# A change to a kernel

A Trainium2 kernel in Tile. Each change is traced through the code before it is run; then its result is given, and at the end why.

## The inputs

From the reference program:

~~~python
D_MODEL = 2048
BATCH = 1
SEQ = 256
DEPTH = 1
CHUNK = 64
LEFT_CHUNKS = 8
BAND = (LEFT_CHUNKS + 1) * CHUNK
MEM_LEN = 256
A_HEADS = 16
A_HEAD_DIM = 64
A_WIDTH = A_HEADS * A_HEAD_DIM
MAX_REL = 128
B_HEADS = 16
QK_NOPE = 128
QK_ROPE = 64
V_HEAD = 128
Q_LORA = 512
KV_LORA = 512
ROPE_THETA = 10000.0
B_WIDTH = B_HEADS * V_HEAD
Q_BLOCK = 128
X_HEADS = 4
X_HEAD_DIM = D_MODEL // X_HEADS
D_FF = 5504
N_BRANCH = 2
IN_SPLITS = (A_WIDTH, 2 * A_WIDTH, 3 * A_WIDTH, 3 * A_WIDTH + Q_LORA,
             3 * A_WIDTH + Q_LORA + KV_LORA + QK_ROPE)
IN_COLS = 3 * A_WIDTH + Q_LORA + KV_LORA + QK_ROPE + N_BRANCH * D_MODEL
ALPHA = (2.0 * DEPTH) ** 0.25
BETA = (8.0 * DEPTH) ** -0.25
LN_EPS = 1e-5
RMS_EPS = 1e-6
NEG_INF = -1e30
kernel_name = 'hybrid_chunked_mla_macaron_deepnorm'
~~~

The reference program's inputs, by name, type and shape:

~~~text
x: float32 [1, 256, 2048]
mem: float32 [1, 256, 2048]
ffn1_w_in: float32 [1, 2048, 11008]
ffn1_w_out: float32 [1, 5504, 2048]
ln_ffn1_g: float32 [1, 2048]
ln_ffn1_b: float32 [1, 2048]
w_in: float32 [1, 2048, 8256]
gate_bias: float32 [1, 4096]
rel_bias: float32 [1, 16, 257]
q_a_norm: float32 [1, 512]
w_q_b: float32 [1, 512, 3072]
kv_a_norm: float32 [1, 512]
w_kv_b: float32 [1, 512, 4096]
w_o_a: float32 [1, 1024, 2048]
w_o_b: float32 [1, 2048, 2048]
w_out: float32 [1, 2048, 2048]
ln_mix_g: float32 [1, 2048]
ln_mix_b: float32 [1, 2048]
mem_ln_g: float32 [1, 2048]
mem_ln_b: float32 [1, 2048]
w_xq: float32 [1, 2048, 2048]
w_xkv: float32 [1, 2048, 4096]
w_xo: float32 [1, 2048, 2048]
ln_x_g: float32 [1, 2048]
ln_x_b: float32 [1, 2048]
ffn2_w_in: float32 [1, 2048, 11008]
ffn2_w_out: float32 [1, 5504, 2048]
ln_ffn2_g: float32 [1, 2048]
ln_ffn2_b: float32 [1, 2048]
~~~

## The kernel

This version passes the check below. Parts that the changes do not touch are left out, as marked.

~~~python
import math
from contextlib import ExitStack, nullcontext
import concourse.bass as bass
import concourse.tile as tile
from concourse import mybir
from concourse.masks import make_identity
from concourse._compat import with_exitstack
F32 = mybir.dt.float32
F32R = mybir.dt.float32r
I32 = mybir.dt.int32
AF = mybir.ActivationFunctionType
ALU = mybir.AluOpType
AX = mybir.AxisListType
PSUM = bass.MemoryType.PSUM
P = 128
S = 256
D = 2048
KT = D // P
# ... lines 19 to 22 left out
B_HEADS, NOPE, ROPE, V_DIM = 16, 128, 64, 128
X_HEADS, X_DIM = 4, 512
LORA = 512
MAX_REL = 128
ALPHA = 2.0 ** 0.25
LN_EPS = 1e-5
RMS_EPS = 1e-6
NEG = -1e30
MAGIC = 0x5F3759DF
# ... lines 32 to 37 stand in the diff
    ("ln_ffn1_g", KT), ("ln_ffn1_b", KT), ("ln_mix_g", KT), ("ln_mix_b", KT),
    ("mem_ln_g", KT), ("mem_ln_b", KT), ("ln_x_g", KT), ("ln_x_b", KT),
    ("gate_bias", 2 * KT), ("q_a_norm", 4), ("kv_a_norm", 4),
):
    VEC[_name] = (_n, _w)
# ... lines 43 to 45 left out
class Act:
    def __init__(self, blocks):
        self.blocks = blocks
    def both(self, kt):
        return self.blocks[kt // 4][:, kt % 4, :, :].rearrange("p a s -> p (a s)")
    def at(self, half, kt):
        return self.blocks[kt // 4][:, kt % 4, half, :]
    def blk(self, half, kt0, n):
        assert kt0 // 4 == (kt0 + n - 1) // 4
        return self.blocks[kt0 // 4][:, kt0 % 4:kt0 % 4 + n, half, :]
class Kernel:
# ... lines 57 to 64 left out
        self.blocks = pool("blocks")
# ... lines 66 to 76 left out
    def block(self, tag, shape=(P, 8, S), dt=F32):
        return self.blocks.tile(list(shape), dt, tag=tag, name=self.name(tag))
    def act(self, tags):
        return Act([self.block(g, (P, 4, 2, S), F32R) for g in tags])
    def w2(self, shape=(P, 512), dt=F32):
        return self.work.tile(list(shape), dt, tag="w2", bufs=5, name=self.name("w2"))
# ... lines 83 to 86 left out
    def mm_tile(self):
        return self.ps_mm.tile([P, 512], F32, tag="mm", name=self.name("mm"))
    def at_tile(self):
        return self.ps_at.tile([P, 512], F32, tag="at", name=self.name("at"))
    def vec(self, name, j):
        return self.vecs[:, VEC[name][0] + j:VEC[name][0] + j + 1]
    def add(self, fn, *weights, held=0, prio=0):
        self.items.append((fn, weights, held, prio))
    def prio(self, offset):
        return self.tc.high_priority(offset=offset) if offset else nullcontext()
    def collect(self, build, *args):
        kept, self.items = self.items, []
        build(*args)
        got, self.items = self.items, kept
        return got
    def weave(self, main, side, prio=SOON):
        for i in range(len(main) + 1):
            for f in side.get(i, ()):
                self.add(f, prio=prio, held=main[i][2] if i < len(main) else 0)
            if i < len(main):
                self.items.append(main[i])
    def run(self):
        queue = [w if isinstance(w, tuple) else (w, None) for _, ws, _, _ in self.items for w in ws]
        ready, nxt, live = [], 0, 0
        def slots(w):
            return 0 if w[1] else -(-w[0].shape[1] // 1024)
        def load(ap, tags):
            n = ap.shape[1]
# ... lines 115 to 121 stand in the diff
                hi, lo = [x[:, c:c + 1024] for x in blk] if tags else self.unit()
                self.nc.scalar.copy(hi[:, :m], raw[:, c:c + m])
                with self.tc.issue_after(self.chain.ins) if self.chain is not None else nullcontext():
# ... lines 125 to 135 stand in the diff
            units = [u for _ in ws for u in ready.pop(0)]
            live -= sum(slots(queue[done + i]) for i in range(len(ws)))
            done = need
            with self.prio(prio):
                fn(units) if ws else fn()
    def split(self, src, hi, lo):
        self.nc.scalar.copy(hi, src)
        self.nc.vector.tensor_tensor(lo, src, hi.bitcast(F32), ALU.subtract)
    def mm_feat(self, ps, w, cols, x, kts):
# ... lines 145 to 151 stand in the diff
                )
    def mm_wide(self, ps, w, x, n=KT):
        for kt in range(n):
# ... lines 155 to 161 stand in the diff
            self.nc.scalar.copy(t, ps[:, S:])
            self.nc.vector.tensor_tensor(t if out is None else out, t, ps[:, :S], ALU.add)
        else:
            self.nc.scalar.mul(t, ps[:, S:], scale)
            self.nc.vector.scalar_tensor_tensor(t if out is None else out, ps[:, :S], scale, t, ALU.mult, ALU.add)
        return t
    def mm_tok(self, ps, tt, w, x, kts, start, stop):
        n = len(kts)
# ... lines 170 to 176 stand in the diff
    def rsqrt(self, v, y, a):
        nc = self.nc
        nc.vector.tensor_scalar(y.bitcast(I32), v.bitcast(I32), -0.5, float(MAGIC), ALU.mult, ALU.add)
        nc.vector.tensor_scalar(v, v, -0.5, None, ALU.mult)
        for _ in range(3):
            if v.shape[1] == 1:
                nc.vector.tensor_scalar(a, y, y, v, ALU.mult, ALU.mult)
                nc.vector.tensor_scalar(y, a, 1.5, y, ALU.add, ALU.mult)
            else:
                nc.vector.tensor_tensor(a, y, y, ALU.mult)
                nc.vector.tensor_tensor(a, a, v, ALU.mult)
                nc.vector.scalar_tensor_tensor(y, a, 1.5, y, ALU.add, ALU.mult)
    def ln_begin(self):
        return self.small.tile([P, 4, 6], F32, tag="bn", name=self.name("bn"))
    def ln_piece(self, st, h, n):
        self.nc.vector.bn_stats(st[:, n, :], h[:, n * 512:(n + 1) * 512])
    def ln_scale(self, st):
        nc = self.nc
        mv, v, y, a = self.sm("mv", 2), self.sm("v", 1), self.sm("y", 1), self.sm("a", 1)
        nc.vector.bn_aggr(mv, st)
        nc.vector.tensor_scalar(v, mv[:, 1:2], LN_EPS, None, ALU.add)
        self.rsqrt(v, y, a)
        nb = self.sm("nb", 1)
        self.chain = nc.vector.scalar_tensor_tensor(nb, mv[:, 0:1], -1.0, y, ALU.mult, ALU.mult)
        return mv[:, 0:1], y, nb
    def ln_T(self, h, mr, tt, ln, xT, qs=range(4)):
        nc = self.nc
        mean, r, nb = mr
        for q in qs:
            hs = h[:, q * 512:(q + 1) * 512]
            if q % 2 == 0:
                nc.vector.tensor_scalar(hs, hs, mean, r, ALU.subtract, ALU.mult)
# ... lines 209 to 217 stand in the diff
                g, b = self.vec(ln + "_g", kt), self.vec(ln + "_b", kt)
                src = ps[:, j * P:(j + 1) * P]
                if j % 2 == 0:
                    nc.scalar.activation(v[:, j, :], src, AF.Identity, bias=b, scale=g)
                else:
                    nc.vector.tensor_scalar(v[:, j, :], src, g, b, ALU.mult, ALU.add)
            hi, lo = (xT.blk(s, 4 * q, 4)[:, :, tt * P:(tt + 1) * P] for s in (0, 1))
            self.split(v, hi, lo)
    def ln_steps(self, ln, st, x):
        def steps(tt):
            e = {}
            def scale():
                e["mr"] = self.ln_scale(st[tt])
            def quarters(qs):
                def fn():
                    if tt == 0 and qs[0] == 0:
                        x["T"] = self.act(["T0", "T1", "T2", "T3"])
                    self.ln_T(self.h[tt], e["mr"], tt, ln, x["T"], qs)
                return fn
            return [scale], [quarters((0, 1))], [quarters((2, 3))]
        return steps
    def gb_apply(self, i, h):
        nc = self.nc
        for q in range(4):
            cs = slice(q * 512, (q + 1) * 512)
            g, b = self.w2(), self.w2()
            nc.gpsimd.dma_start(g, self.t["gb"][i, 0:1, cs].to_broadcast([P, 512]))
            nc.gpsimd.dma_start(b, self.t["gb"][i, 1:2, cs].to_broadcast([P, 512]))
            for tt in range(2):
                hs = h[tt][:, cs]
                nc.vector.tensor_tensor(hs, hs, g, ALU.mult)
                nc.vector.tensor_tensor(hs, hs, b, ALU.add)
    def setup(self):
        nc, t = self.nc, self.t
        self.ones = self.const.tile([P, P], F32, name="ones")
# ... lines 253 to 256 left out
        self.ident = self.const.tile([P, P], F32, name="ident")
# ... lines 258 to 266 left out
    def start(self):
        nc, t = self.nc, self.t
        xT = self.act(["T0", "T1", "T2", "T3"])
        warm = self.at_tile()
        for _ in range(WARM):
            nc.tensor.matmul(warm[:, :P], self.ones, self.ones, start=True, stop=True)
        ps = [self.mm_tile() for _ in range(4)]
        xr = self.block("H0", (P, KT // 2, S)), self.block("H1", (P, KT // 2, S))
        for q in range(4):
            v = xr[q // 2][:, q % 2 * 4:q % 2 * 4 + 4, :]
            raw = self.raw_tile()
            w = raw.rearrange("p (c k) -> p c k", c=4)
            src = t["ffn1_w_in"][0:2, :, :, q * 512:(q + 1) * 512].rearrange("f g p k -> p (f g) k")
# ... lines 280 to 293 left out
            for c in range(4):
                for j in range(4):
                    kt, col = 4 * q + j, c % 2 * 512 + j * P
                    w = [x[:, col:col + P] for x in hi[c // 2]]
                    nc.tensor.matmul(ps[c], w[0], xT.both(kt), start=(kt == 0), stop=False)
                    nc.tensor.matmul(ps[c][:, :S], w[1], xT.at(0, kt), start=False, stop=(kt == KT - 1))
        return xT, ps
    def load_rest(self):
        nc, t = self.nc, self.t
        with self.tc.issue_after(self.last_load.ins):
            for tt in range(2):
                nc.sync.dma_start(self.h[tt], t["x"][tt])
            nc.sync.dma_start(self.vecs, t["vecs"])
            nc.sync.dma_start(self.rope, t["rope"])
    def raw_tile(self):
        return self.wraw.tile([P, 2048], F32, tag="raw", name=self.name("raw"))
# ... lines 310 to 325 stand in the diff
            for f in range(nf):
                if first is not None and half == 0 and f == 6:
                    self.add(self.load_rest)
# ... lines 329 to 348 stand in the diff
            with self.prio(SOON if n == 3 and st is not None else 0):
                finish_(tt, n, ps)
        def finish_(tt, n, ps):
            hs = h[tt][:, n * 512:(n + 1) * 512]
            if scale:
                nc.vector.scalar_tensor_tensor(hs, hs, ALPHA, ps, ALU.mult, ALU.add)
            else:
                nc.vector.tensor_tensor(hs, hs, ps, ALU.add)
            if st is not None:
                if n == 0:
                    st[tt] = self.ln_begin()
                self.ln_piece(st[tt], h[tt], n)
        kept = {}
        def part(n, tts, i, ps, tags=None, held=0, keep=False, again=False):
            grp = groups[i]
            def fn(w=None):
                if keep:
                    kept[i] = w
                w = kept.pop(i) if again else w
                for tt in tts:
                    if i == 0:
                        ps[tt] = self.mm_tile()
                    self.mm_tok(ps[tt], tt, w, x(), grp, i == 0, i == len(groups) - 1)
# ... lines 372 to 374 left out
            k = k0 + grp[0]
            ap = t[wname][n, :, k * 512:(k + len(grp)) * 512]
            self.add(fn, *(() if again else ((ap, tags),)), held=held)
        last = len(groups) - 4
        for n in range(4):
            ps = {}
# ... lines 381 to 392 stand in the diff
        src = s if src is None else src
        n = len(spans)
        m, r = self.sm("sm_m", 2), self.sm("sm_r", 2)
        for i, (a, b) in enumerate(spans):
            nc.vector.tensor_reduce(m[:, i:i + 1], src[:, a:b], AX.X, ALU.max)
        nc.vector.tensor_scalar(m, m, -scale, None, ALU.mult)
        for i, (a, b) in enumerate(spans):
            nc.scalar.activation(s[:, a:b], src[:, a:b], AF.Exp, bias=m[:, i:i + 1], scale=scale,
                                 accum_out=r[:, i:i + 1])
# ... lines 402 to 411 stand in the diff
    def mixer(self, xT, st, steps):
        nc, t = self.nc, self.t
        SPANS = ((0, P), (P, 3 * P))
        e = self.__dict__
        va, kept = {}, {}
        def val(n, tts, g, ps, tags=None, held=0, keep=False, again=False):
            def fn(w=None):
                if keep:
                    kept[g] = w
                w = kept.pop(g) if again else w
                for tt in tts:
                    if g == 0:
                        ps[tt] = self.mm_tile()
# ... lines 425 to 438 stand in the diff
        for g in range(4):
            val(1, (0, 1), g, ps1)
        self.add(lambda: self.gb_apply(0, self.h), prio=LATE)
        def lat(which, j):
            def fn(w):
                if which == 0 and j == 0:
                    self.lat = self.block("X2")
                ps = self.mm_tile()
                self.mm_wide(ps, w, xT())
                self.total(ps, self.lat[:, 4 * which + j, :])
            self.add(fn, t["w_lat"][4 * which + j])
        def rms(which):
            def fn():
                if which == 0:
                    self.sq = self.block("X3")
# ... lines 454 to 458 left out
                for j in range(4):
                    nc.tensor.matmul(ps[:, :S], self.ones, sq[:, j, :], start=(j == 0), stop=(j == 3))
                v, y, a = self.w1(), self.w1(), self.w1()
                nc.vector.tensor_scalar(v, ps[:, :S], 1.0 / LORA, RMS_EPS, ALU.mult, ALU.add)
                self.rsqrt(v, y, a)
                for j in range(4):
                    nc.vector.scalar_tensor_tensor(
                        l[:, j, :], l[:, j, :], self.vec(("q_a_norm", "kv_a_norm")[which], j), y,
                        ALU.mult, ALU.mult)
                self.split(l, self.c.blk(0, 4 * which, 4), self.c.blk(1, 4 * which, 4))
            self.add(fn)
        for j in range(4):
            lat(0, j)
        for j in range(4):
# ... lines 473 to 479 stand in the diff
            a, b = self.total(ps), self.w1()
            swap(b, a)
            nc.vector.tensor_tensor(self.krope, a, self.rope[:, 0, :], ALU.mult)
            nc.vector.tensor_tensor(b, b, self.rope[:, 1, :], ALU.mult)
            nc.vector.tensor_tensor(self.krope, self.krope, b, ALU.add)
        self.add(kpe, t["w_lat"][8])
        qk, sc, pt = {}, {}, {}
        oA = {}
        def a_proj(i):
            def one(k):
                def fn(w):
                    ps = self.mm_tile()
                    self.mm_wide(ps, w, xT())
                    qk[i, k] = self.total(ps)
# ... lines 494 to 504 left out
        def a_scores(i):
            def fn():
                for j in range(2):
                    bias = self.w2((P, 3 * P))
# ... lines 509 to 520 left out
            def fn():
                for j in range(2):
                    pt[i, j] = self.transpose_p(sc.pop((i, j)), (0, P, 2 * P))
# ... lines 524 to 528 left out
            def fn():
                if i == 0:
                    oA["t"] = self.act(["H4", "H5"])
                ps = self.at_tile()
                for j in range(2):
                    c = (2 * i + j) * A_DIM
                    pv(ps[64 * j:64 * j + 64], lambda kt: va["t"][:, kt, c:c + A_DIM], pt.pop((i, j)))
                self.split(ps[:, :S], oA["t"].at(0, i), oA["t"].at(1, i))
# ... lines 537 to 539 left out
            def fn(w, g=g):
                if g == 0:
                    self.rt = self.block("X2")
                for j in range(4):
                    ps = self.mm_tile()
                    self.mm_feat(ps[:, :S], w, [(j // 2, j % 2 * 512 + k * P) for k in range(4)], self.c, range(4))
                    (nc.scalar.copy if j % 2 else nc.vector.tensor_copy)(self.rt[:, 4 * g + j, :], ps[:, :S])
# ... lines 547 to 571 left out
        def b_proj(h):
# ... lines 573 to 581 left out
            def fn(w):
                for k in range(2):
                    ps = self.mm_tile()
                    self.mm_feat(ps[:, :S], w, [(0, k * 512 + j * P) for j in range(4)], self.c,
                                 range(4 * k, 4 * k + 4))
                    v = self.w1()
                    (nc.scalar.copy if k == 0 else nc.vector.tensor_copy)(v, ps[:, :S])
                    bq[h, k] = v
            self.add(fn, t["w_nope"][h])
        def b_scores(h):
            def fn():
                rows = slice(64 * (h % 2), 64 * (h % 2) + 64)
                ps = scores([(bq.pop((h, 0)), bq.pop((h, 1))),
                             (self.rt[rows, h // 2, :], self.krope[rows])], CAUSAL)
                s = self.w2()
                with self.prio(NEAR):
                    nc.vector.scalar_tensor_tensor(s[:, :3 * P], ps[:, :3 * P], float((NOPE + ROPE) ** -0.5),
                                                   self.mask, ALU.mult, ALU.add)
                    self.softmax(s, SPANS)
                bsc[h] = s
            self.add(fn)
        def b_trans(h):
            def fn():
                bpt[h] = self.transpose_p(bsc.pop(h), (0, P, 2 * P))
            self.add(fn)
        def b_out(h):
            def fn():
                if h == 0:
                    oB["t"] = self.act(["H0", "H1", "H2", "H3"])
                ps = self.at_tile()
                pv(ps, lambda kt: bv["t"][:, h // 4 % 2, kt, h % 4 * P:h % 4 * P + P], bpt.pop(h))
# ... lines 613 to 625 stand in the diff
        for m in range(KT):
            for k in range(2):
                def gate(w, m=m, k=k):
                    ps = self.mm_tile()
                    self.mm_wide(ps, w, xT())
                    g = self.total(ps)
                    nc.scalar.activation(g, g, AF.Sigmoid, bias=self.vec("gate_bias", k * KT + m))
                    gt[k] = g
                self.add(gate, t["w_gate"][k * KT + m])
            def ya(w, m=m):
                if m == 0:
                    mix["t"] = self.act(["X0", "X1", "X2", "X3"])
                ps = self.mm_tile()
                self.mm_wide(ps, w, oA["t"], 8)
                nc.vector.tensor_tensor(gt[0], gt[0], self.total(ps), ALU.mult)
            def yb(w, m=m):
                ps = self.mm_tile()
                self.mm_wide(ps, w, oB["t"])
                nc.vector.tensor_tensor(gt[1], gt[1], self.total(ps), ALU.mult)
                nc.vector.tensor_tensor(gt[1], gt[1], gt[0], ALU.add)
                self.split(gt[1], mix["t"].at(0, m), mix["t"].at(1, m))
# ... lines 647 to 682 stand in the diff
                if n == 0 and g == 0:
                    e["v"] = [self.block(f"X{tt}", (P, D)) for tt in range(2)]
                for tt in range(2):
                    if g == 0:
                        ps[tt] = self.mm_tile()
                    self.mm_tok(ps[tt], tt, w, e["mT"], range(4 * g, 4 * g + 4), g == 0, g == 3)
                if g == 3:
                    nc.scalar.copy(e["v"][0][:, n * 512:(n + 1) * 512], ps[0])
                    nc.vector.tensor_copy(e["v"][1][:, n * 512:(n + 1) * 512], ps[1])
            self.add(fn, t["w_xv"][n, :, g * 2048:(g + 1) * 2048])
        def all_items():
            for j in range(KT):
                key(j)
            for n in range(4):
                ps = {}
                for g in range(4):
                    val(n, g, ps)
        a, b = steps(0), steps(1)
        self.weave(self.collect(all_items), {
            0: a[0] + b[0], 2: a[1], 4: a[2], 6: b[1], 8: b[2]}, prio=0)
# ... lines 703 to 745 stand in the diff
            if h + 1 < X_HEADS:
                proj(h + 1)
            if h > 0:
                trans(h - 1)
            if h < X_HEADS:
# ... lines 751 to 757 stand in the diff
        def load():
            e["gb"] = [self.block(f"T{j}", (P, D)) for j in range(2)]
            for j in range(2):
                nc.gpsimd.dma_start(e["gb"][j], t["gb"][3, j:j + 1, :].to_broadcast([P, D]))
        def steps(tt):
            def fn():
                mean, r, _ = self.ln_scale(st[tt])
                g, b = e["gb"]
                for q in range(4):
                    cs = slice(q * 512, (q + 1) * 512)
                    hs = h[tt][:, cs]
                    nc.vector.scalar_tensor_tensor(hs, hs, mean, g[:, cs], ALU.subtract, ALU.mult)
                    nc.vector.scalar_tensor_tensor(hs, hs, r, b[:, cs], ALU.mult, ALU.add)
                    (nc.sync if q % 2 else nc.scalar).dma_start(self.out[0, tt * P:(tt + 1) * P, cs], hs)
            return [fn], [], []
        return load, steps
    def build(self):
        self.setup()
        xT0, ps0 = self.start()
        x = {"T": xT0}
# ... lines 778 to 793 stand in the diff
@with_exitstack
def kernel_body(ctx: ExitStack, tc: tile.TileContext, t, out):
    Kernel(ctx, tc, t, out).build()
def _feat(w):
    k, n = w.shape
    return w.reshape(k // P, P, n // P, P).transpose(2, 1, 0, 3).reshape(n // P, P, k)
def _tok(w):
    k, n = w.shape
    return w.reshape(k // P, P, n // 512, 512).transpose(2, 1, 0, 3).reshape(n // 512, P, k // P * 512)
def _cols(v):
    return v.reshape(-1, P).T
def _layout(i):
    import numpy as np
    a = {k: np.asarray(v) for k, v in i.items()}
    r = {}
    x, mem = a["x"][0], a["mem"][0]
# ... lines 810 to 819 stand in the diff
    r["w_va"] = _tok(w[:, 2 * aw:3 * aw])
    c = 3 * aw
    pe = w[:, c + 2 * LORA:c + 2 * LORA + ROPE]
    r["w_lat"] = np.concatenate([_feat(w[:, c:c + 2 * LORA]), _feat(np.concatenate([pe, pe], 1))], 0)
    r["w_gate"] = _feat(w[:, c + 2 * LORA + ROPE:])
    wq = a["w_q_b"][0].reshape(LORA, B_HEADS, NOPE + ROPE)
    wkv = a["w_kv_b"][0].reshape(LORA, B_HEADS, NOPE + V_DIM)
    nope = lambda m: _feat(m.reshape(LORA, -1))
    r["w_nope"] = np.concatenate([nope(wq[:, :, :NOPE]), nope(wkv[:, :, :NOPE])], 2)
    qr = _feat(wq[:, :, NOPE:].reshape(LORA, -1))
    r["w_qr"] = qr.reshape(2, 4, P, LORA).transpose(0, 2, 1, 3).reshape(2, P, 4 * LORA)
    r["w_v"] = _tok(wkv[:, :, NOPE:].reshape(LORA, -1))
# ... lines 832 to 863 left out
~~~

## The check

Each version is built for the chip and then run in the instruction-level simulator with its race detector on. The run must end, and the outputs must be finite and agree with the reference within bounds. A version can fail by a data race, a semaphore race, a deadlock, NaN or inf, wrong values, a read of memory that it has not written, or a refusal by the build. The simulator fills memory that was never written with NaN and refuses most reads of bytes that still belong to an earlier tile. Tile gives a tile its slot at its first write; tiles of one tag take their slots in the order in which the code first writes them, while other ready work may be reordered; a deadlock over slots is found when the kernel is built. The race detector takes semaphore waits and drains, with what follows from them, as order. Queue order serves between TensorE's matmuls and transposes, except in the row-tile case below; on another engine it does not order a compute instruction's write after an earlier compute instruction's read, whatever the distance. It also counts as data races, when nothing orders them, two engines on one PSUM bank and 32-partition quadrant, reads included; two matmuls from different row tiles of one tiling mode into one bank and quadrant; and two Pool instructions in which different Q7 cores both read or both write the same 16 partitions, the cores being counted from each operand's start partition. A wait on an engine's compute instruction covers its earlier compute instructions. Most reads of SBUF or PSUM bytes last written under another tensor's name are refused, padding included.

## Change 1, to the kernel above

~~~diff
--- before.py
+++ after.py
@@ -32,6 +32,8 @@
 UNITS = 4
 SOON, NEAR, LATE = 400, 100, -400
 WARM = 10
+HEADS = ("H4", "H5", "X2", "X3")
+PASSES = ((0, 0), (0, 1), (1, 0))
 VEC = {}
 _n = 0
 for _name, _w in (
@@ -115,7 +117,7 @@
             raw = self.raw_tile()
             self.last_load = self.nc.sync.dma_start(raw[:, :n], ap)
             if tags:
-                blk = [self.block(g, (P, 2048), F32R) for g in tags]
+                blk = [self.block(g, (P, 2048), F32R) for g in tags[:2]]
             got = []
             for c in range(0, n, 1024):
                 m = min(1024, n - c)
@@ -125,11 +127,18 @@
                     self.nc.vector.tensor_tensor(lo[:, :m], raw[:, c:c + m], hi[:, :m].bitcast(F32), ALU.subtract)
                 got.append((hi, lo))
             return got
+        def early(w):
+            return w[1] is not None and len(w[1]) > 2
+        def ahead(need, held):
+            if nxt < need:
+                return True
+            n = sum(not early(w) for w in queue[need:nxt])
+            return (nxt < need + 5 and (early(queue[nxt]) or n < 2)
+                    and held + live + slots(queue[nxt]) <= UNITS)
         done = 0
         for fn, ws, held, prio in self.items:
             need = done + len(ws)
-            while nxt < len(queue) and (
-                    nxt < need or nxt < need + 2 and held + live + slots(queue[nxt]) <= UNITS):
+            while nxt < len(queue) and ahead(need, held):
                 live += slots(queue[nxt])
                 ready.append(load(*queue[nxt]))
                 nxt += 1
@@ -145,7 +154,7 @@
         n = len(kts)
         for j, kt in enumerate(kts):
             u, c = cols[j]
-            for k, (wi, xi) in enumerate(((0, 0), (0, 1), (1, 0))):
+            for k, (wi, xi) in enumerate(PASSES):
                 self.nc.tensor.matmul(
                     ps, w[u][wi][:, c:c + P], x.at(xi, kt),
                     start=(j == 0 and k == 0), stop=(j == n - 1 and k == 2),
@@ -155,7 +164,7 @@
             c = kt % 8 * P
             hi, lo = (u[:, c:c + P] for u in w[kt // 8])
             self.nc.tensor.matmul(ps, hi, x.both(kt), start=(kt == 0), stop=False)
-            self.nc.tensor.matmul(ps[:, :S], lo, x.at(0, kt), start=False, stop=(kt == n - 1))
+            self.last_mm = self.nc.tensor.matmul(ps[:, :S], lo, x.at(0, kt), start=False, stop=(kt == n - 1))
     def total(self, ps, out=None, scale=1.0):
         t = self.w1()
         if scale == 1.0:
@@ -170,7 +179,7 @@
         for j, kt in enumerate(kts):
             u, c = j // 2, j % 2 * 512
             for k, (wi, xi) in enumerate(((0, 0), (1, 0), (0, 1))):
-                self.nc.tensor.matmul(
+                self.last_mm = self.nc.tensor.matmul(
                     ps, x.at(xi, kt)[:, tt * P:(tt + 1) * P], w[u][wi][:, c:c + 512],
                     start=(start and j == 0 and k == 0), stop=(stop and j == n - 1 and k == 2),
                 )
@@ -209,9 +218,10 @@
             else:
                 nc.scalar.activation(hs, hs, AF.Identity, bias=nb, scale=r)
             ps = self.at_tile()
-            for j in range(4):
-                kt = 4 * q + j
-                nc.tensor.transpose(ps[:, j * P:(j + 1) * P], h[:, kt * P:(kt + 1) * P], self.ident)
+            with self.tc.issue_after(self.last_mm.ins):
+                for j in range(4):
+                    kt = 4 * q + j
+                    nc.tensor.transpose(ps[:, j * P:(j + 1) * P], h[:, kt * P:(kt + 1) * P], self.ident)
             v = self.w2((P, 4, P))
             for j in range(4):
                 kt = 4 * q + j
@@ -310,16 +320,20 @@
     def unit(self):
         return (self.whi.tile([P, 1024], F32R, tag="hi", name=self.name("hi")),
                 self.wlo.tile([P, 1024], F32R, tag="lo", name=self.name("lo")))
-    def ffn(self, tag, xT, st, first=None, steps=None, late=None):
+    def ffn(self, tag, xT, st, first=None, steps=None, late=None, before=None, tags=None):
         nc, t, h = self.nc, self.t, self.h
         f0 = 0
+        sT = self.gates(xT, before) if before else {}
         for half, nf in enumerate(F_SPLIT):
             hid = []
-            def act(g_ps, u_ps, f, hid=hid):
+            def act(g_ps, u_ps, f, hid=hid, nf=nf):
                 if f == 0:
-                    hid.append(self.act([f"H{j}" for j in range(6)]))
-                s = self.total(g_ps)
-                nc.scalar.activation(s, s, AF.Silu)
+                    hid.append(self.act([f"H{j}" for j in range(-(-nf // 4))]))
+                if g_ps is None:
+                    s = sT["t"][:, f, :]
+                else:
+                    s = self.total(g_ps)
+                    nc.scalar.activation(s, s, AF.Silu)
                 v = self.total(u_ps, scale=0.5)
                 nc.vector.tensor_tensor(v, v, s, ALU.mult)
                 self.split(v, hid[0].at(0, f), hid[0].at(1, f))
@@ -329,20 +343,56 @@
                 if half == 0 and f < 2 and first is not None:
                     self.add(lambda f=f, act=act: act(first[2 * f], first[2 * f + 1], f))
                     continue
-                ps = []
-                def part(w, f=f, ps=ps, act=act):
+                done = before and half == 0 and f < 4
+                ps = [None] if done else []
+                def part(w, f=f, ps=ps, act=act, done=done):
                     ps.append(self.mm_tile())
                     self.mm_wide(ps[-1], w, xT())
+                    if done and f == 0:
+                        sT["turn"](1)
                     if len(ps) == 2:
                         act(*ps, f)
-                for g in range(2):
+                for g in range(1 if done else 0, 2):
                     self.add(part, t[tag + "_w_in"][f0 + f, g])
+                if done and f == 0:
+                    self.add(lambda: self.gb_apply(2, self.h), prio=LATE)
             if half and late:
                 self.add(late)
             self.out_proj(tag + "_w_out", f0, nf, lambda hid=hid: hid[0], half == 0,
-                          None if half == 0 else st, steps if half else None)
+                          None if half == 0 else st, steps if half else None, tags)
             f0 += nf
-    def out_proj(self, wname, k0, nk, x, scale, st, steps=None):
+    def gates(self, xT, before):
+        nc, t = self.nc, self.t
+        s, sT, ps, kept = {}, {}, {}, {}
+        def turn(tt):
+            p = self.at_tile()
+            for j in range(4):
+                nc.tensor.transpose(p[:, j * P:(j + 1) * P], s[tt][:, j * P:(j + 1) * P], self.ident)
+            if "t" not in sT:
+                sT["t"] = self.block("X0")
+            (nc.scalar.copy if tt else nc.vector.tensor_copy)(
+                sT["t"][:, :4, tt * P:(tt + 1) * P], p.rearrange("p (j q) -> p j q", j=4))
+        sT["turn"] = turn
+        def part(tt, g, tags=None, held=0, keep=False, again=False):
+            def fn(w=None):
+                if keep:
+                    kept[g] = w
+                w = kept.pop(g) if again else w
+                if g == 0:
+                    ps[tt] = self.mm_tile()
+                self.mm_tok(ps[tt], tt, w, xT(), range(4 * g, 4 * g + 4), g == 0, g == 3)
+                if g == 3:
+                    s[tt] = self.w2()
+                    nc.scalar.activation(s[tt], ps[tt], AF.Silu)
+                    if tt:
+                        turn(0)
+            ap = t["w_gate2"][0, :, g * 2048:(g + 1) * 2048]
+            self.add(fn, *(() if again else ((ap, tags),)), held=held)
+        first = self.collect(lambda: self.skewed(
+            part, (), (None, None, ("X0", "X1", "early"), ("H4", "H5"))))
+        self.weave(first, dict(zip((0, 2, 3), before)))
+        return sT
+    def out_proj(self, wname, k0, nk, x, scale, st, steps=None, tags=None):
         nc, t, h = self.nc, self.t, self.h
         groups = [list(range(i, min(i + 4, nk))) for i in range(0, nk, 4)]
         def finish(tt, n, ps):
@@ -381,12 +431,13 @@
             for i in range(len(groups) if n < 3 or steps is None else last):
                 part(n, (0, 1), i, ps)
         if steps is not None:
-            self.skewed(lambda tt, j, **kw: part(3, (tt,), last + j, ps, **kw), steps(0))
-    def skewed(self, part, steps):
-        tags = (None, None, ("X0", "X1"), ("X2", "X3"))
-        for j, held in enumerate((0, 2, 4, 4)):
-            part(0, j, tags=tags[j], held=held, keep=True)
-        main = self.collect(lambda: [part(1, j, held=held, again=True) for j, held in enumerate((4, 2, 0, 0))])
+            self.skewed(lambda tt, j, **kw: part(3, (tt,), last + j, ps, **kw), steps(0), tags)
+    def skewed(self, part, steps, tags=None):
+        tags = tags or (None, None, ("X0", "X1"), ("X2", "X3"))
+        held = [2 * sum(g is None for g in tags[:j]) for j in range(5)]
+        for j in range(4):
+            part(0, j, tags=tags[j], held=held[j], keep=True)
+        main = self.collect(lambda: [part(1, j, held=held[4] - held[j], again=True) for j in range(4)])
         self.weave(main, dict(zip((0, 2, 3), steps)))
     def softmax(self, s, spans, src=None, scale=1.0):
         nc = self.nc
@@ -402,10 +453,14 @@
         nc.vector.reciprocal(r, r)
         for i, (a, b) in enumerate(spans):
             nc.vector.tensor_scalar(s[:, a:b], s[:, a:b], r[:, i:i + 1], None, ALU.mult)
-    def transpose_p(self, s, cols):
+    def transpose_p(self, s, cols, halves=False):
         ps = self.at_tile()
         for i, c in enumerate(cols):
             self.nc.tensor.transpose(ps[:, i * P:(i + 1) * P], s[:, c:c + P], self.ident)
+        if halves:
+            pT = [self.w2(dt=F32R) for _ in range(2)]
+            self.split(ps, *pT)
+            return pT
         pT = self.w2()
         self.nc.scalar.copy(pT[:, :len(cols) * P], ps[:, :len(cols) * P])
         return pT
@@ -425,14 +480,16 @@
                     self.mm_tok(ps[tt], tt, w, xT(), range(4 * g, 4 * g + 4), g == 0, g == 3)
                 if g == 3:
                     if "t" not in va:
-                        va["t"] = self.block("H0", (P, 2, 1024))
+                        va["t"] = self.block("H1", (P, 2, 1024))
                     for tt in tts:
                         (nc.vector.tensor_copy if tt else nc.scalar.copy)(
                             va["t"][:, tt, n * 512:(n + 1) * 512], ps[tt])
             ap = t["w_va"][n, :, g * 2048:(g + 1) * 2048]
             self.add(fn, *(() if again else ((ap, tags),)), held=held)
         ps = {}
-        first = self.collect(lambda: self.skewed(lambda tt, g, **kw: val(0, (tt,), g, ps, **kw), ()))
+        first = self.collect(lambda: self.skewed(
+            lambda tt, g, **kw: val(0, (tt,), g, ps, **kw), (),
+            (None, None, ("H5", "H0", "early"), ("X0", "X1"))))
         a, b, c = steps(1)
         self.weave(first, {0: a, 2: b, 3: c})
         ps1 = {}
@@ -473,7 +530,7 @@
             lat(1, j)
         def swap(dst, src):
             for b in range(4):
-                nc.gpsimd.dma_start(dst[32 * b:32 * b + 32], src[32 * (b ^ 1):32 * (b ^ 1) + 32])
+                nc.sync.dma_start(dst[32 * b:32 * b + 32], src[32 * (b ^ 1):32 * (b ^ 1) + 32])
         def kpe(w):
             ps = self.mm_tile()
             self.mm_wide(ps, w, xT())
@@ -613,13 +670,14 @@
                 self.split(ps[:, :S], oB["t"].at(0, h), oB["t"].at(1, h))
             self.add(fn)
         b_proj(0)
+        b_proj(1)
         for h in range(B_HEADS + 1):
             if h < B_HEADS:
                 b_scores(h)
             if h > 0:
                 b_trans(h - 1)
-            if h + 1 < B_HEADS:
-                b_proj(h + 1)
+            if h + 2 < B_HEADS:
+                b_proj(h + 2)
             if h > 0:
                 b_out(h - 1)
         mix, gt = {}, {}
@@ -647,36 +705,54 @@
             self.add(ya, t["w_o_a"][m])
             self.add(yb, t["w_o_b"][m])
         main = self.collect(self.out_proj, "w_out", 0, KT, lambda: mix["t"], True, st)
-        pre = self.mem_norm()
-        self.weave(main, dict(zip((0, 1, 3, 5, 6, 7, 8, 9, 10), pre)), prio=0)
+        self.weave(main, self.mem_norm(), prio=0)
     def mem_norm(self):
         nc, t = self.nc, self.t
         e = self.mem = {}
         def load():
-            e["m"] = [self.block(f"H{4 + tt}", (P, D)) for tt in range(2)]
-            for tt in range(2):
-                nc.gpsimd.dma_start(e["m"][tt], t["mem"][tt])
+            e["m"] = [self.block(f"T{tt}", (P, D)) for tt in range(2)]
+            e["raw"] = [self.block(f"H{4 + j}") for j in range(2)]
+            for j in range(2):
+                nc.gpsimd.dma_start(e["m"][j], t["mem"][j])
+            for j in range(2):
+                nc.gpsimd.dma_start(e["raw"][j], t["memT"][:, 8 * j:8 * j + 8, :])
         def stat():
-            e["mr"] = []
+            e["diag"] = self.w2((P, 4, P))
             for tt in range(2):
                 st = self.ln_begin()
                 for n in range(4):
                     self.ln_piece(st, e["m"][tt], n)
-                e["mr"].append(self.ln_scale(st))
+                mean, r, _ = self.ln_scale(st)
+                for k, v in enumerate((mean, r)):
+                    nc.vector.tensor_scalar(e["diag"][:, 2 * k + tt, :], self.ident, v, None, ALU.mult)
             e["mT"] = self.act(["H0", "H1", "H2", "H3"])
-        def quarters(tt, qs):
-            return lambda: self.ln_T(e["m"][tt], e["mr"][tt], tt, "mem_ln", e["mT"], qs)
-        return [[load], [], [stat]] + [[quarters(tt, (q,))] for tt in range(2) for q in range(4)][:5] + [
-            [quarters(1, (1,)), quarters(1, (2,)), quarters(1, (3,))]]
+        def spread():
+            ps = self.at_tile()
+            for j in range(4):
+                nc.tensor.matmul(ps[:, j * P:(j + 1) * P], self.ones, e["diag"][:, j, :], start=True, stop=True)
+            e["mr"] = self.w2((P, 2, 1, S))
+            nc.scalar.copy(e["mr"].rearrange("p a o s -> p (a o s)"), ps)
+        def quarter(q):
+            def fn():
+                v = e["raw"][q // 2][:, q % 2 * 4:q % 2 * 4 + 4, :]
+                for k, op in enumerate((ALU.subtract, ALU.mult)):
+                    nc.vector.tensor_tensor(v, v, e["mr"][:, k].to_broadcast([P, 4, S]), op)
+                for j in range(4):
+                    kt = 4 * q + j
+                    nc.scalar.activation(v[:, j, :], v[:, j, :], AF.Identity,
+                                         bias=self.vec("mem_ln_b", kt), scale=self.vec("mem_ln_g", kt))
+                self.split(v, e["mT"].blk(0, 4 * q, 4), e["mT"].blk(1, 4 * q, 4))
+            return fn
+        return {0: [load], 3: [stat], 5: [spread], 6: [quarter(0)], 8: [quarter(1)], 10: [quarter(2)], 12: [quarter(3)]}
     def mem_kv(self, st, steps):
         nc, t, e = self.nc, self.t, self.mem
         def key(j):
             def fn(w):
-                if j % 8 == 0:
-                    e["k", j // 8] = self.block(f"H{4 + j // 8}")
+                if j == 0:
+                    e["k"] = self.act(HEADS)
                 ps = self.mm_tile()
                 self.mm_wide(ps, w, e["mT"])
-                self.total(ps, e["k", j // 8][:, j % 8, :])
+                self.split(self.total(ps), e["k"].at(0, j), e["k"].at(1, j))
             self.add(fn, t["w_xk"][j])
         def val(n, g, ps):
             def fn(w):
@@ -703,43 +779,48 @@
         self.add(lambda: self.gb_apply(1, self.h))
     def cross(self, xT, st, steps):
         nc, t, e = self.nc, self.t, self.mem
-        q, sc, pt, o = {}, {}, {}, {}
+        q, v, sc, pt, o = {}, {}, {}, {}, {}
         def proj(h):
             for j in range(4):
                 def fn(w, j=j):
-                    if h == 0 and j == 0:
-                        q["t"] = self.block("X2")
+                    if j == 0:
+                        q[h] = self.act([f"H{h % 2}"])
                     ps = self.mm_tile()
                     self.mm_wide(ps, w, xT())
-                    self.total(ps, q["t"][:, 4 * (h % 2) + j, :])
+                    self.split(self.total(ps), q[h].at(0, j), q[h].at(1, j))
                 self.add(fn, t["w_xq"][4 * h + j])
         def scores(h):
             def fn():
                 ps = self.at_tile()
                 for tt in range(2):
                     for j in range(4):
-                        f = 4 * h + j
-                        nc.tensor.matmul(ps[:, tt * S:(tt + 1) * S], q["t"][:, 4 * (h % 2) + j, tt * P:(tt + 1) * P],
-                                         e["k", f // 8][:, f % 8, :], start=(j == 0), stop=(j == 3))
+                        for k, (a, b) in enumerate(PASSES):
+                            nc.tensor.matmul(ps[:, tt * S:(tt + 1) * S], q[h].at(a, j)[:, tt * P:(tt + 1) * P],
+                                             e["k"].at(b, 4 * h + j), start=(j + k == 0), stop=(j == 3 and k == 2))
                 s = self.w2()
                 with self.prio(NEAR):
                     self.softmax(s, ((0, S), (S, 2 * S)), src=ps,
                                  scale=float(1.0 / math.sqrt(X_DIM)))
                 sc[h] = s
+                v[h] = self.block(f"H{2 + h % 2}", (P, 2, 2, X_DIM), F32R)
+                for kt in range(2):
+                    self.split(e["v"][kt][:, h * X_DIM:(h + 1) * X_DIM], v[h][:, 0, kt, :], v[h][:, 1, kt, :])
             self.add(fn)
         def trans(h):
-            self.add(lambda: pt.__setitem__(h, self.transpose_p(sc.pop(h), (0, S, P, S + P))))
+            self.add(lambda: pt.__setitem__(h, self.transpose_p(sc.pop(h), (0, S, P, S + P), True)))
         def out(h):
             def fn():
-                if h == 0:
-                    o["t"] = self.act(["H0", "H1", "H2", "H3"])
+                o[h] = self.act([HEADS[h]])
                 for j in range(4):
-                    f = 4 * h + j
                     ps = self.at_tile()
                     for kt in range(2):
-                        nc.tensor.matmul(ps[:, :S], e["v"][kt][:, f * P:(f + 1) * P], pt[h][:, kt * S:(kt + 1) * S],
-                                         start=(kt == 0), stop=(kt == 1))
-                    self.split(ps[:, :S], o["t"].at(0, f), o["t"].at(1, f))
+                        for k, (a, b) in enumerate(PASSES):
+                            nc.tensor.matmul(ps[:, :S], v[h][:, a, kt, j * P:(j + 1) * P],
+                                             pt[h][b][:, kt * S:(kt + 1) * S],
+                                             start=(kt + k == 0), stop=(kt == 1 and k == 2))
+                    self.split(ps[:, :S], o[h].at(0, j), o[h].at(1, j))
+                if h == X_HEADS - 1:
+                    o["t"] = Act([o[i].blocks[0] for i in range(X_HEADS)])
             self.add(fn)
         proj(0)
         for h in range(X_HEADS + 1):
@@ -751,7 +832,8 @@
                 scores(h)
             if h > 0:
                 out(h - 1)
-        self.out_proj("w_xo", 0, KT, lambda: o["t"], True, st, steps)
+        self.out_proj("w_xo", 0, KT, lambda: o["t"], True, st, steps, (
+            ("T0", "T1", "early"), ("T2", "T3", "early"), ("H0", "H1", "early"), ("H2", "H3", "early")))
     def final_steps(self, st):
         nc, t, h = self.nc, self.t, self.h
         e = {}
@@ -778,16 +860,13 @@
         xT = lambda: x["T"]
         st = [None, None]
         ln = [self.ln_steps(n, st, x) for n in ("ln_ffn1", "ln_mix", "ln_x")]
-        self.ffn("ffn1", xT, st, ps0, ln[0])
+        self.ffn("ffn1", xT, st, ps0, ln[0], tags=(
+            ("T0", "T1", "early"), ("T2", "T3", "early"), ("X0", "X1", "early"), ("X2", "X3", "early")))
         self.mixer(xT, st, ln[0])
         self.mem_kv(st, ln[1])
         self.cross(xT, st, ln[2])
-        for g in ln[2](1):
-            for f in g:
-                self.add(f, prio=SOON)
-        self.add(lambda: self.gb_apply(2, self.h), prio=LATE)
         load, fin = self.final_steps(st)
-        self.ffn("ffn2", xT, st, None, fin, load)
+        self.ffn("ffn2", xT, st, None, fin, load, ln[2](1))
         for f in fin(1)[0]:
             self.add(f, prio=SOON)
         self.run()
@@ -810,10 +889,12 @@
     r["x"] = x.reshape(2, P, D)
     r["xT"] = x.T.reshape(KT, P, S).transpose(1, 0, 2)
     r["mem"] = mem.reshape(2, P, D)
+    r["memT"] = mem.T.reshape(KT, P, S).transpose(1, 0, 2)
     for f in ("ffn1", "ffn2"):
         w = a[f + "_w_in"][0]
         r[f + "_w_in"] = np.stack([_feat(w[:, :D_FF]), _feat(w[:, D_FF:])], 1)
         r[f + "_w_out"] = _tok(a[f + "_w_out"][0])
+    r["w_gate2"] = _tok(a["ffn2_w_in"][0][:, :512])
     w = a["w_in"][0]
     aw = A_HEADS * A_DIM
     r["w_qk"] = np.stack([_feat(w[:, :aw]), _feat(w[:, aw:2 * aw])], 1)
~~~

### Trace

1. Hunks in order.
 - `HEADS`, `PASSES`: constants.
 - `load`: takes `tags[:2]`. `ahead`: new prefetch rule over `queue`, `need`, `nxt`, `live`.
 - `mm_wide`, `mm_tok`: record `last_mm`. `ln_T`: transposes sit under `issue_after(last_mm)`.
 - `ffn`: `gates`, `ceil(nf/4)` H blocks, `gb_apply(2)` moved inside. `gates`: new, tags X0, X1, H4, H5, w2, at, mm.
 - `out_proj`/`skewed`: tags argument, computed `held`.
 - `transpose_p`: two F32R w2 halves. `va["t"]`: H0 to H1; its weights use H5/H0 and X0/X1.
 - `swap`: queue gpsimd to sync. `b_proj`: two heads ahead.
 - `mem_norm`: transposed memory `memT`, diag matmul. `mem_kv` and `cross`: split k, q, v, o in H and X tags.
 - `build`, `_layout`: rewiring, `memT`, `w_gate2`.

2. `ahead`. Can an early load be traced before the last reader of its tag's older tile? `w_xo`, n=3, has g0..g3 on T0/T1, T2/T3, H0/H1, H2/H3, all early. Twelve weights (n=0..2) precede g0, and the limit `nxt < need + 5` reaches at most five ahead. The T readers (`proj(3)`), q in H0/H1 and v in H2/H3 all end by `out(3)`, before the first of those twelve. Closed.

3. Behind them stand the gates' weights G0, G1 (units), G2 (X0, X1, early), G3 (H4, H5, not early). H4 and H5 hold `o[0]` and `o[1]`, read as late as the repeated parts of the `w_xo` items. At item g2 the window is g3, G0, G1, G2, G3; for G3, `n` counts G0 and G1, so `n < 2` is false. At g3 and the four repeated parts the same two are counted. Only at gates' `part(0,0)`, with `need` past G0, does n become 1 and G3 load, after every reader of `o`. X0/X1 held `e["v"]`, last read in `scores(3)`.

4. Units. At `w_xo` g0, held is 0 and G0, G1 take 4 = UNITS. In gates, `held` becomes [0,2,4,4,4], so the parts have 0,2,4,4 and the repeats 4,2,0,0, the old numbers. At `part(0,1)`, 2 held + 2 live = 4 admits only tagged loads. At repeat 1, 2 + 0 + 2 admits one weight, after G0's units were read. No overrun.

5. `skewed` with T weights against `x["T"] = self.act(["T0", "T1", "T2", "T3"])`. Steps enter at main positions 0, 2, 3. Position 0 is only `scale`; the T allocation comes at position 2, after `part(1,0)` read T0/T1 and `part(1,1)` read T2/T3. The order of first writes agrees with the order of use.

6. `ffn1` then `va`. G2 of `va` goes to H5/H0 early. `F_SPLIT` is left out; 5504/128 = 43 tiles. If the second half is at most 20 tiles, hid takes H0..H4 and H5 is free. G2 is then traced at the second skewed weight (window g3, g4, G0, G1, G2), after hid group 0 in H0 was read by the ordinary n=3 part. With 21 or more tiles H5 would still have a later reader. The printed lines do not fix this; it remains a risk. `va["t"]` in H1 is first written at g=3, tt=0; with five groups hid's H1 is group 1, read last by `part(1,0)` of the skew. `oB` takes H1 at `b_out(0)`, after the A heads.

7. `gates` arithmetic. `w_gate2` is the first 512 gate columns as [1, P, 8192], and slices g*2048 give four K-tiles of 512. `ps[tt]` is tokens × 512; Silu goes to `s[tt]`; `turn` transposes four 128 blocks into `sT["t"][:, :4, tt*P:...]`. `act` reads f = 0..3 only, all written: `turn(0)` in `part(1,3)`, `turn(1)` in the f=0 up part, before `act`. For `done`, `ps = [None]` becomes length 2 after one up product, so `act(None, u_ps, f)` runs. X0 for sT follows weight G2, whose last reader is `part(1,2)`. Nothing there is unwritten.

8. w2 with 5 slots in gates: four `v` tiles of `ln_T` that free in turn, then `s[0]` and `s[1]`. Two long-lived tiles leave three. `gb_apply(2)` is added after the f=0 part and takes pairs. In-place `h`: `ln[2](1)` is woven into gates, before `gb_apply(2)` multiplies h, and the residual `ALPHA` step comes later. Order holds.

9. `ln_T` edge. Could the transposes wait on a matmul that waits on them? `last_mm` is always traced earlier and its operands come from earlier code, so the edge points backward. It is first set by ffn1's `mm_wide`, before any `ln_T`. Closed.

10. `mem_norm`. m in T0/T1 follows the mixer's xT, last read by the gates; raw in H4/H5 follows oA. `diag[:, 2k+tt]` is ident times a [P,1] scalar; ones.T @ diag puts each token's value on all partitions, so columns are mean tt0, tt1, r tt0, r tt1, matching (2,1,256). Four start/stop matmuls share a bank, but each is complete by itself; the Trainium skill's PSUM page says a first matmul clears bits, not data, so earlier columns survive. `e["mr"][:, k]` is (P,1,S), broadcast to (P,4,S) with both inputs in SBUF at partition 0. Subtract, multiply, then gain and bias per feature partition: correct for the transposed layout. w2 holds diag and mr, then mr alone to position 12; positions run below 16.

11. `mem_kv`: `e["k"]` in H4, H5, X2, X3 follows raw (last read at quarter 3) and `mix["t"]`. x["T"] then reuses T0/T1, whose m tiles were read in `stat`.

12. `cross`, h=0: proj(1) on H1, scores(0) reads `e["k"].at(b, 0..3)`, which is block H4, and writes `v[0]` in H2. h=1: `q[2]` in H0 after scores(0); trans(0); scores(1) writes `v[1]` in H3; out(0) allocates `o[0]` in H4, whose k block only head 0 read. h=2: scores(2) reuses H2 after out(0). h=4: trans(3), out(3), then `o["t"]` assembled. Live w2 at worst, in code order, is two halves and s(h): 3 of 5. `start=(j + k == 0)` and `stop` at the last pass give one group per 256 columns; the second group's start clears bits only after the first is complete. Softmaxed P transposed in order (0, S, P, S+P) puts keys 0..127 for both token tiles in columns 0..255, as `out` expects. All pairs are F32R.

13. `transpose_p` split reads PSUM once per instruction, legal for ScalarE and VectorE, and Tile orders the two engines on that bank. `swap` on sync is a plain F32 copy, within what the DMA page allows HWDGE. `b_proj(h+2)`: after scores(h) pops, heads h+1 and h+2 hold four w1 tiles; the w1 count and the middle of `b_proj` are left out.

14. Forecast: no fault is met in the printed lines. The remaining risks are unseen: `F_SPLIT` for H5, the w1 depth, and lines 573–581. The riskiest new access is `o[h]` written over k's block in H4; it is closed by `e["k"].at(b, 4 * h + j)` touching one block per head before `out(h - 1)`. A pass is expected.

Verdict before the run: it passes the check (chance of passing: 77 in 100).

### Result

The version passed the check.

## Why change 1 passed

A near version read memory that it had not written, or went out of bounds:

~~~text
RuntimeError: Attempt to read data for sbuf tensor X0_2615_16169 (id: 2185) accessed memory that's potentially conflicting with
  - X0_2587_15976 (line 80, id: 2164)
~~~

From that version to this one (the hunks that bear on the fault; 17 others are left out):

~~~diff
--- before.py
+++ after.py
@@ -338,5 +346,5 @@
                 done = before and half == 0 and f < 4
                 ps = [None] if done else []
-                def part(w, f=f, ps=ps, act=act):
+                def part(w, f=f, ps=ps, act=act, done=done):
                     ps.append(self.mm_tile())
                     self.mm_wide(ps[-1], w, xT())
~~~

The easiest place to break is `sT["t"]` in `ffn2`: `act` reads all 256 columns of `sT["t"][:, f, :]`, while `turn(0)` fills only columns 0 to 127. Columns 128 to 255 come from `sT["turn"](1)`, guarded by `if done and f == 0`. That `part` runs only in `run`, after both loops of `ffn` have ended. By then the loop variable `done` is False, since its last assignment has `half` 1. The default `done=done` in `def part(w, f=f, ps=ps, act=act, done=done)` keeps the value of the trip, so `turn(1)` runs before `act`.

The near version has no such default, so its `part` sees the final `done` and skips `turn(1)`. `ps = [None] if done else []` is evaluated in the loop, so `act(None, u_ps, f)` still reads the full width. The bytes of those columns still belong to the tile that held X0 before. The message names two X0 tiles: likely `X0_2615` is `sT["t"]` and `X0_2587` the gate weight loaded into X0 and X1.

The deciding rules are Python's late binding, from the code, and the check's refusal of bytes last written under another name, as the message shows.

The trace in hindsight. The forecast was right. Step 7 decided it for this risk: it has `turn(1)` "in the f=0 up part, before `act`" and concludes "Nothing there is unwritten". Both are true, but it never asked which `done` the delayed closure sees, so `done=done`, the closing line, goes unnamed.

Recounted: the 43 tiles, the window at g2 and the `held` lists all agree with the code.

Steps 6 and 13 rested on left-out lines (`F_SPLIT`, the w1 count, the middle of `b_proj`). The pass settles those doubts for this build in the simulator only, without showing the values; the chip was not run.

To carry over. When a change queues closures built in a loop and run later, check that every loop variable they read, flags included, is bound as a default. Then check that a conditional write guarded by such a flag covers every byte its reader takes.
